# A change to a kernel

A Trainium2 kernel in Tile. Each change is traced through the code before it is run; then its result is given, and at the end why.

## The reference

~~~python
import numpy as np
def setup_inputs():
    batch, heads, seq, dim = 8, 12, 512, 64
    depth = int(np.log2(seq))
    return {
        "Q": np.random.randn(batch, heads, seq, dim).astype(np.float32),
        "K": np.random.randn(batch, heads, seq, dim).astype(np.float32),
        "V": np.random.randn(batch, heads, seq, dim).astype(np.float32),
    }
def reference(Q: np.ndarray, K: np.ndarray, V: np.ndarray) -> np.ndarray:
    batch, heads, seq, dim = Q.shape
    scale = 1.0 / np.sqrt(dim)
    mask = np.zeros((seq, seq))
    for i in range(seq):
        mask[i, i] = 1
        parent = i
        while parent > 0:
            parent = (parent - 1) // 2
            mask[i, parent] = 1
    scores = np.einsum('bhqd,bhkd->bhqk', Q, K) * scale
    scores = scores + (1 - mask) * (-1e9)
    weights = np.exp(scores - np.max(scores, axis=-1, keepdims=True))
    weights = weights / (np.sum(weights, axis=-1, keepdims=True) + 1e-10)
    return np.einsum('bhqk,bhkd->bhqd', weights, V).astype(np.float32)
import numpy as _np_drawn
_drawn = setup_inputs
def setup_inputs():
    _np_drawn.random.seed(105976188)
    return _drawn()
~~~

## The kernel

This version passes the check below.

~~~python
from contextlib import ExitStack
import numpy as np
import ml_dtypes
import concourse.bass as bass
import concourse.tile as tile
from concourse import bass_utils, mybir
from concourse._compat import with_exitstack
CODE = 2048.0
CODE_ROWS = 40
LOADED_ROWS = 48
NOUT = 10
BEHIND = 8
UNITS = (
    ("A", 3), ("B", 3), ("L", 3), ("L", 1), ("A", 0), ("B", 0),
    ("T", 3), ("T", 1), ("T", 0), ("T", 2),
    ("A", 1), ("B", 1), ("L", 0), ("L", 2), ("A", 2), ("B", 2),
)
ROWS = {"T": 0, "L": 32, "A": 64, "B": 96}
TOP = 6
TILE2 = (2, 10, 12, 0)
SELF = (2, 3, 2, 3)
ORDER = (2, 0, 3, 1)
PLACE = (1, 3, 0, 2)
KEY_SLOTS = ((3, 0), (1, 2))
def _nodes(u0):
    return np.concatenate(
        [4 * (ROWS[kind] + np.arange(32)) + t for kind, t in UNITS[u0:u0 + 4]]
    )
def _path(n):
    return [1.0 if c == "1" else -1.0 for c in bin(n + 1)[3:]]
def _mask_codes():
    k1 = np.zeros((64, 128), np.float32)
    q1 = np.zeros((64, 4, 4, 32), np.float32)
    k2 = np.zeros((64, 128), np.float32)
    q2 = np.zeros((64, 4, 4, 32), np.float32)
    def key(codes, row, bits, col, node):
        path = _path(node)
        assert len(path) <= bits
        codes[row:row + len(path), col] = np.array(path) * CODE
        codes[row + bits, col] = -len(path) * CODE
    def query(codes, row, bits, col, node):
        path = _path(node)[:bits]
        codes[(slice(row, row + len(path)),) + col] = path
        codes[(row + bits,) + col] = 1.0
    for c, node in enumerate(_nodes(TOP)):
        key(k1, 0, 7, c, node)
    for t in range(4):
        for c, node in enumerate(_nodes(TILE2[t])):
            key(k2, 10 * t, 9, c, node)
        for p in range(128):
            node = 4 * p + t
            col = (p % 4, PLACE[t], p // 4)
            query(q1, 0, 7, col, node)
            if p >= 32:
                query(q2, 10 * (SELF[t] if p < 64 else t), 9, col, node)
    return np.concatenate([k1, q1.reshape(64, -1), k2, q2.reshape(64, -1)], axis=1)
def _permutations():
    eye = np.eye(128, dtype=np.float32)
    blocks = []
    for block in (0, 1, 0, 2, 3):
        rows = [32 * h + 8 * block + c for c in range(8) for h in range(4)]
        blocks.append(eye[:, rows])
    return np.concatenate([eye] + blocks, axis=1)
@with_exitstack
def kernel_body(
    ctx: ExitStack,
    tc: tile.TileContext,
    Q: bass.AP,
    K: bass.AP,
    V: bass.AP,
    out: bass.AP,
):
    nc = tc.nc
    B, H, S, D = Q.shape
    P = nc.NUM_PARTITIONS
    assert S == 512 and D == 64 and P == 128 and (B * H) % 8 == 0
    scale = float(1.0 / np.sqrt(D))
    NH = B * H
    KB = 8
    GP = KB // 2
    NG = NH // KB
    NP = NG * GP
    fp32 = mybir.dt.float32
    bf16 = mybir.dt.bfloat16
    u32 = mybir.dt.uint32
    AF = mybir.ActivationFunctionType
    ALU = mybir.AluOpType
    Kc = K.rearrange("b h (p s) d -> (b h p) (s d)", s=16)
    Qc = Q.rearrange("b h (p s) d -> (b h p) (s d)", s=16)
    Vr = V.rearrange("b h (p t) d -> p (b h) (t d)", t=4)
    Or = out.rearrange("b h (p t) d -> p (b h) (t d)", t=4)
    perm_dram = nc.inline_tensor(_permutations().astype(ml_dtypes.bfloat16), name="tree_eye")
    code_dram = nc.inline_tensor(
        _mask_codes()[0:LOADED_ROWS].astype(ml_dtypes.bfloat16), name="tree_codes"
    )
    ctx.enter_context(tc.manual_schedule())
    consts = ctx.enter_context(tc.tile_pool(name="consts", bufs=1))
    loads = ctx.enter_context(tc.tile_pool(name="loads", bufs=3))
    beside = ctx.enter_context(tc.tile_pool(name="beside", bufs=2))
    work = ctx.enter_context(tc.tile_pool(name="work", bufs=2))
    etpool = ctx.enter_context(tc.tile_pool(name="etpool", bufs=3))
    small = ctx.enter_context(tc.tile_pool(name="small", bufs=4))
    opool = ctx.enter_context(tc.tile_pool(name="opool", bufs=NOUT))
    psS = ctx.enter_context(tc.tile_pool(name="psS", bufs=1, space=bass.MemoryType.PSUM))
    psT = ctx.enter_context(tc.tile_pool(name="psT", bufs=2, space=bass.MemoryType.PSUM))
    psO = ctx.enter_context(tc.tile_pool(name="psO", bufs=1, space=bass.MemoryType.PSUM))
    ptile = consts.tile([P, 288], bf16)
    codes = consts.tile([P, 1280], bf16)
    first = {name: opool.tile([P, 2, 16, D], fp32, name="of") for name in "KQ"}
    def first_load(eng, name, a):
        src = {"K": Kc, "Q": Qc}[name]
        return eng.dma_start(
            out=first[name][:, a, :, :].rearrange("p s d -> p (s d)"),
            in_=src[P * a:P * a + P, :],
        )
    first_load(nc.sync, "K", 0)
    first_load(nc.scalar, "K", 1)
    nc.sync.dma_start(out=ptile[:, :], in_=perm_dram.ap())
    first_load(nc.scalar, "Q", 1)
    first_load(nc.sync, "Q", 0)
    nc.sync.dma_start(out=codes[0:LOADED_ROWS, :], in_=code_dram.ap())
    eye = ptile[:, 0:128]
    def perm(start):
        return bass.AP(
            ptile.tensor, ptile[:, 128 + 32 * start:129 + 32 * start].offset,
            [list(ptile[:, :].ap[0]), [32 * (3 - start), 2], [1, 64]],
        )
    perms = (perm(1), perm(0))
    k1code = codes[:, 0:128]
    q1code = codes[:, 128:640]
    k2code = codes[:, 640:768]
    q2code = codes[:, 768:1280]
    idle = consts.tile([P, 512], bf16)
    nc.vector.memset(idle[:, :], 0.0)
    warm = small.tile([P, 1], fp32, name="warm")
    nc.vector.memset(warm[:, :], 0.0)
    nc.scalar.activation(out=warm[:, :], in_=warm[:, :], func=AF.Exp, scale=scale)
    NV = 3
    NE = 3
    vts, e2s = [], []
    for n in range(NE):
        e2_n = consts.tile([P, 2, 4, 128], bf16, name=f"e2_{n}")
        nc.vector.memset(e2_n[:, :, :, 0:32], 0.0)
        e2s.append(e2_n)
    for n in range(NV):
        vt_n = consts.tile([P, KB, 5, D + 2], bf16, name=f"vt{n}")
        nc.vector.memset(vt_n[:, :, :, D:D + 1], 1.0)
        vts.append(vt_n)
    ksts, qsts, vsts, kbs, qbs, kts, qts = {}, {}, {}, {}, {}, {}, {}
    pss, obs, ets, ofs = {}, {}, {}, {}
    def load_coarse(kept, name, src, g):
        kept[g] = loads.tile([P, 2, 16, D], bf16, name=name)
        rows = src[32 * KB * g:32 * KB * (g + 1), :]
        return nc.gpsimd.dma_start(
            out=kept[g][:, :, :, :].rearrange("p a s d -> p a (s d)"),
            in_=rows.rearrange("(a r) c -> r a c", a=2),
        )
    def load_k(g):
        return load_coarse(ksts, "kst", Kc, g)
    def load_q(g):
        return load_coarse(qsts, "qst", Qc, g)
    def load_v(g):
        vsts[g] = loads.tile([P, KB, 4, D], bf16, name="vst")
        return nc.gpsimd.dma_start(
            out=vsts[g][:, :, :, :].rearrange("p h t d -> p h (t d)"),
            in_=Vr[:, KB * g:KB * (g + 1), :],
        )
    def put_beside(copy, g, name, halves=(0, 2)):
        kept, out = {"K": (ksts, kbs), "Q": (qsts, qbs)}[name]
        if g not in out:
            out[g] = beside.tile([P, 16, 2, D], bf16, name=name + "b")
        lo, hi = halves
        dst = out[g][:, :, lo:hi, :].rearrange("p s a d -> p a s d")
        if g == 0:
            return copy(out=dst, in_=first[name][:, lo:hi, :, :])
        copy(out=dst, in_=kept[g][:, lo:hi, :, :])
    def spread(copy, g, part):
        vt, vst = vts[g % NV][:, :, :, :].bitcast(u32), vsts[g][:, :, :, :].bitcast(u32)
        w = D // 2
        if part < 4:
            tile0, slot, step = ((1, 3, -3), (1, 1, 1), (2, 0, 3), (2, 2, -1))[part]
            src = vst[32:64, :, slot, :]
            src = bass.AP(
                src.tensor, src.offset, [list(src.ap[0]), list(src.ap[1]), [step * w, 2], [1, w]]
            )
            dst = vt[32 * part:32 * part + 32, :, tile0:tile0 + 3:2, 0:w]
        elif part < 6:
            r = part - 4
            src = vst[64:128, :, 1 - r:4 - r:2, :]
            dst = vt[64 * r:64 * r + 64, :, 2 - r:5 - r:2, 0:w]
        else:
            j = part - 6
            src = vst[0:32, :, UNITS[TOP + j][1], :]
            dst = vt[32 * j:32 * j + 32, :, 0, 0:w]
        return copy(out=dst, in_=src)
    def transpose(g, j):
        if j < 2:
            ps = psT.tile([P, 8, 8, 4, 4], bf16, name="pt")
            for b, t in enumerate(KEY_SLOTS[j]):
                for k in range(4):
                    nc.tensor.transpose(
                        out=ps[:, 4 * b:4 * b + 4, :, k, :].rearrange("p u c h -> p (u c) h"),
                        in_=kbs[g][:, 4 * k + t, :, :].rearrange("p a d -> p (a d)"),
                        identity=perms[b],
                    )
        else:
            ps = psT.tile([P, 2, 4, 4, 32], bf16, name="pt")
            for kk in range(2):
                for t in range(4):
                    nc.tensor.transpose(
                        out=ps[:, kk, :, PLACE[t], :],
                        in_=qbs[g][:, 4 * (2 * (j - 2) + kk) + t, :, :].rearrange("p a d -> p (a d)"),
                        identity=eye,
                    )
        pss[g, j] = ps
    def evac(g, j):
        ps = pss.pop((g, j))
        if j < 2:
            if j == 0:
                kts[g] = work.tile([P, 16, 128], bf16, name="kt")
            src = ps[:, :, :, :, :].rearrange("p (x u) c k h -> p x u (c k h)", x=2)
            base = kts[g][:, :, :]
            def dst(first_unit, x, y):
                return bass.AP(
                    base.tensor, base[:, first_unit:first_unit + 1, :].offset,
                    [list(base.ap[0]), [128 * x, 2], [128 * y, 2], [1, 128]],
                )
            nc.vector.tensor_copy(out=dst((0, 10)[j], 4, 1), in_=src[:, :, 2:4, :])
            nc.vector.tensor_copy(out=dst((2, 3)[j], 6, 4), in_=src[:, :, 0:2, :])
        else:
            if j == 2:
                qts[g] = work.tile([P, 4, 4, 128], bf16, name="qt")
            nc.vector.tensor_copy(
                out=qts[g][:, 2 * (j - 2):2 * (j - 1), :, :].rearrange("p k h n -> p (k h n)"),
                in_=ps[:, :, :, :, :].rearrange("p k h t c -> p (k h t c)"),
            )
    def keys(i, a, u):
        g, x = divmod(i, GP)
        return kts[g][64 * a:64 * a + 64, :, :].rearrange("p u (j h) -> p (u j) h", h=4)[
            :, 32 * u:32 * u + 128, x
        ]
    def queries(i, a, lo, hi):
        g, x = divmod(i, GP)
        return qts[g][64 * a:64 * a + 64, :, x, lo // 4:hi // 4]
    def columns(whole, lo, hi):
        return whole.rearrange("p (k n) -> p k n", k=4)[:, :, lo // 4:hi // 4]
    def scores1(i):
        sp = psS.tile([P, 2, 512], fp32, name="s1")
        for a in range(2):
            rows = slice(64 * a, 64 * a + CODE_ROWS)
            nc.tensor.matmul(
                out=sp[:, a, :], lhsT=k1code[rows, :], rhs=q1code[rows, :], start=True, stop=False
            )
        for a in range(2):
            nc.tensor.matmul(
                out=columns(sp[:, a, :], 0, 512), lhsT=keys(i, a, TOP),
                rhs=queries(i, a, 0, 512), start=False, stop=True,
            )
        et = etpool.tile([P, 2, 4, 128], bf16, name="e1")
        nc.scalar.activation(
            out=et[:, :, :, :].rearrange("p a t (c k) -> p a (t c) k", k=4),
            in_=sp[:, :, :].rearrange("p a (k n) -> p a n k", k=4),
            func=AF.Exp, scale=scale,
        )
        ets[i] = et
    def scores2(i):
        sp = psS.tile([P, 2, 512], fp32, name="s2")
        for a in range(2):
            rows = slice(64 * a, 64 * a + CODE_ROWS)
            nc.tensor.matmul(
                out=columns(sp[:, a, :], 32, 512), lhsT=k2code[rows, :],
                rhs=columns(q2code[rows, :], 32, 512), start=True, stop=False,
            )
        for t, lo, hi in ((2, 32, 192), (0, 192, 256), (3, 288, 448), (1, 448, 512)):
            for a in range(2):
                nc.tensor.matmul(
                    out=columns(sp[:, a, :], lo, hi), lhsT=keys(i, a, TILE2[t]),
                    rhs=queries(i, a, lo, hi), start=False, stop=t == 1,
                )
        e2 = e2s[i % NE]
        src = sp[:, :, :].rearrange("p a (k t c) -> p a t c k", k=4, t=4)
        for a in range(2):
            nc.scalar.activation(
                out=e2[:, a, :, 32:128].rearrange("p t (c k) -> p t c k", k=4),
                in_=src[:, a, :, 8:32, :], func=AF.Exp, scale=scale,
            )
    def values(i):
        g, x = divmod(i, GP)
        if i < NP - 1:
            obs[i] = ob = psO.tile([P, 2, 512], fp32, name="ob")
        else:
            obs[i] = ob = psS.tile([P, 2, 512], fp32, name="s1")
        e1, e2, vt = ets.pop(i), e2s[i % NE], vts[g % NV]
        def product(e, a, t, tile_v, lo=0, hi=128, **flags):
            nc.tensor.matmul(
                out=ob[lo:hi, a, 65 * t:65 * t + 65],
                lhsT=e[:, a, PLACE[t], lo:hi],
                rhs=vt[:, GP * a + x, tile_v, 0:D + 1],
                **flags,
            )
        def halves(a):
            for t in (0, 1):
                product(e2, a, t, 1 + SELF[t], 0, 64, start=False, stop=t == 1)
                product(e2, a, t, 1 + t, 64, 128, start=False, stop=t == 1)
        for a in range(2):
            for t in range(4):
                product(e1, a, t, 0, start=t == 0, stop=False)
            for t in (2, 3):
                product(e2, a, t, 1 + t, start=False, stop=False)
            if i == NP - 1:
                halves(a)
        if i < NP - 1:
            for a in range(2):
                halves(a)
    def norm(i):
        g, x = divmod(i, GP)
        if x == 0:
            ofs[g] = opool.tile([P, 2, GP, 4, D], fp32, name="of")
        o4 = obs.pop(i)[:, :, 0:260].rearrange("p a (t c) -> p a t c", c=D + 1)
        rec = small.tile([P, 2, 4, 1], fp32, name="rec")
        for a, n in ((0, 2),) if i < NP - 1 else ((0, 1), (1, 1)):
            nc.vector.reciprocal(out=rec[:, a:a + n, :, :], in_=o4[:, a:a + n, :, D:D + 1])
            nc.vector.tensor_tensor(
                out=ofs[g][:, a:a + n, x, :, :],
                in0=o4[:, a:a + n, :, 0:D],
                in1=rec[:, a:a + n, :, :].to_broadcast([P, n, 4, D]),
                op=ALU.mult,
            )
    def store(eng, g, a):
        h = KB * g + GP * a
        return eng.dma_start(
            out=Or[:, h:h + GP, :],
            in_=ofs[g][:, a, :, :, :].rearrange("p h t d -> p h (t d)"),
        )
    def store_pair(eng, i, a=0, n=2):
        g, x = divmod(i, GP)
        h = KB * g + GP * a + x
        return eng.dma_start(
            out=Or[:, h:h + GP * (n - 1) + 1:GP, :],
            in_=ofs[g][:, a:a + n, x, :, :].rearrange("p h t d -> p h (t d)"),
        )
    def spread_all(copy, g, parts):
        for part in parts:
            spread(copy, g, part)
    def pool_program():
        yield -1, load_v, 0
        for g in (1, 2):
            yield -1, load_k, g
            yield -1, load_q, g
            yield -1, load_v, g
        yield -1, load_k, 3
        yield -1, load_q, 3
        yield -1, spread_pool, 0
        stored = 0
        for g in range(1, NG):
            yield 4 * g - 8, beside_q, g
            yield 4 * g - 8, spread_pool, g
            if g + 2 < NG:
                yield 4 * g - 3, load_v, g + 2
            if g + 3 < NG:
                yield 4 * g - 3, load_k, g + 3
                yield 4 * g - 3, load_q, g + 3
            while stored < g + 3 - BEHIND:
                for a in range(2):
                    yield 4 * stored + 5, store, (stored, a)
                stored += 1
        for g in range(stored, NG - 1):
            for a in range(2):
                yield 4 * g + 5, store, (g, a)
        for x in range(3):
            yield NP - 3 + x, store_pair, NP - 4 + x
    def beside_q(g):
        put_beside(nc.gpsimd.tensor_copy, g, "Q")
    POOL_PARTS = (6, 7, 8, 9, 4, 5)
    VECTOR_PARTS = (0, 1, 2, 3)
    def spread_pool(g):
        spread_all(nc.gpsimd.tensor_copy, g, POOL_PARTS if g else ())
    program = list(pool_program())
    def pool(i):
        while program and program[0][0] <= i:
            _, f, g = program.pop(0)
            if f is store:
                f(nc.gpsimd, *g)
            elif f is store_pair:
                f(nc.gpsimd, g)
            else:
                f(g)
    def spin(name, n):
        pool, tile_name = (psS, "s1") if name == "s1" else (psO, "ob")
        tile = pool.tile([P, 2, 512], fp32, name=tile_name)
        for _ in range(n):
            nc.tensor.matmul(
                out=tile[:, 0, :], lhsT=idle[:, 0:128], rhs=idle[:, :], start=True, stop=True
            )
    def turn_of(g, j):
        early = {1: (2, 3, 3, 3), 2: (5, 6, 7, 7), 3: (9, 10, 11, 11), 4: (12, 13, 14, 15)}
        return early[g][j] if g in early else 4 * (g - 1) + j
    def beside_turn(g):
        return {1: 1, 2: 4, 3: 8, 4: 11}.get(g, 4 * (g - 1) - 1)
    def spread_turns(g):
        return {0: (0, 0, 0, 0), 1: (4, 4, 4, 4)}.get(g, tuple(4 * g - 3 + n for n in range(4)))
    pool(-1)
    spin("s1", 12)
    for lo, copy in ((0, nc.vector.tensor_copy), (1, nc.scalar.copy)):
        put_beside(copy, 0, "K", (lo, lo + 1))
    for lo, copy in ((1, nc.scalar.copy), (0, nc.vector.tensor_copy)):
        put_beside(copy, 0, "Q", (lo, lo + 1))
    nc.scalar.copy(out=codes[64:64 + CODE_ROWS, :], in_=codes[0:CODE_ROWS, :])
    for j in range(4):
        transpose(0, j)
        evac(0, j)
    for i in range(NP + 1):
        if i < NP:
            scores1(i)
            scores2(i)
        steps = [(g, j) for g in range(1, NG) for j in range(4) if turn_of(g, j) == i]
        for n, (g, j) in enumerate(steps):
            transpose(g, j)
            evac(g, j)
            if n == 0 and i >= 1:
                values(i - 1)
                norm(i - 1)
        if not steps and i >= 1:
            values(i - 1)
            norm(i - 1)
        if i == 0:
            spread_all(nc.scalar.copy, 0, (4, 5))
            spread_all(nc.vector.tensor_copy, 0, (6, 7, 8, 9, 0, 1, 2, 3))
        for g in range(1, NG):
            for part, turn in zip(VECTOR_PARTS, spread_turns(g)):
                if turn == i:
                    spread(nc.vector.tensor_copy, g, part)
            if beside_turn(g) == i:
                put_beside(nc.vector.tensor_copy, g, "K")
        pool(i)
    assert not program
    store_pair(nc.sync, NP - 1, 0, 1)
    store_pair(nc.scalar, NP - 1, 1, 1)
_INS = ['Q', 'K', 'V']
_OUTS = [((8, 12, 512, 64), 'float32')]
def kernel(**inputs):
    import numpy as _np
    import concourse.bacc as _bacc
    import concourse.tile as _tile
    from concourse import mybir as _mybir
    from concourse.bass_utils import run_bass_kernel_spmd as _run
    nc = _bacc.Bacc("TRN2", target_bir_lowering=False, num_devices=1)
    arrays, args = {}, []
    for name in _INS:
        a = _np.ascontiguousarray(inputs[name])
        if a.dtype.kind in "iu":
            a = a.astype(_np.int64)
        arrays[f"in_{name}_dram"] = a
        args.append(nc.dram_tensor(f"in_{name}_dram", a.shape, _mybir.dt.from_np(a.dtype), kind="ExternalInput").ap())
    for i, (shape, dtype) in enumerate(_OUTS):
        dt = _mybir.dt.from_np(_np.dtype(dtype))
        args.append(nc.dram_tensor(f"out_{i}_dram", shape, dt, kind="ExternalOutput").ap())
    with _tile.TileContext(nc) as tc:
        kernel_body(tc, *args)
    r = _run(nc, [arrays], core_ids=[0])
    got = tuple(r.results[0][f"out_{i}_dram"] for i in range(len(_OUTS)))
    return got[0]
~~~

## The check

Each version is built for the chip and then run in the instruction-level simulator with its race detector on. The run must end, and the outputs must be finite and agree with the reference within bounds. A version can fail by a data race, a semaphore race, a deadlock, NaN or inf, wrong values, a read of memory that it has not written, or a refusal by the build. The simulator fills memory that was never written with NaN and refuses most reads of bytes that still belong to an earlier tile. Tile gives a tile its slot at its first write; tiles of one tag take their slots in the order in which the code first writes them, while other ready work may be reordered; a deadlock over slots is found when the kernel is built.

## Change 1, to the kernel above

~~~diff
--- before.py
+++ after.py
@@ -96,7 +96,6 @@
     ctx.enter_context(tc.manual_schedule())
     consts = ctx.enter_context(tc.tile_pool(name="consts", bufs=1))
     loads = ctx.enter_context(tc.tile_pool(name="loads", bufs=3))
-    beside = ctx.enter_context(tc.tile_pool(name="beside", bufs=2))
     work = ctx.enter_context(tc.tile_pool(name="work", bufs=2))
     etpool = ctx.enter_context(tc.tile_pool(name="etpool", bufs=3))
     small = ctx.enter_context(tc.tile_pool(name="small", bufs=4))
@@ -146,7 +145,7 @@
         vt_n = consts.tile([P, KB, 5, D + 2], bf16, name=f"vt{n}")
         nc.vector.memset(vt_n[:, :, :, D:D + 1], 1.0)
         vts.append(vt_n)
-    ksts, qsts, vsts, kbs, qbs, kts, qts = {}, {}, {}, {}, {}, {}, {}
+    ksts, qsts, vsts, kts, qts = {}, {}, {}, {}, {}
     pss, obs, ets, ofs = {}, {}, {}, {}
     def load_coarse(kept, name, src, g):
         kept[g] = loads.tile([P, 2, 16, D], bf16, name=name)
@@ -165,15 +164,11 @@
             out=vsts[g][:, :, :, :].rearrange("p h t d -> p h (t d)"),
             in_=Vr[:, KB * g:KB * (g + 1), :],
         )
-    def put_beside(copy, g, name, halves=(0, 2)):
-        kept, out = {"K": (ksts, kbs), "Q": (qsts, qbs)}[name]
-        if g not in out:
-            out[g] = beside.tile([P, 16, 2, D], bf16, name=name + "b")
-        lo, hi = halves
-        dst = out[g][:, :, lo:hi, :].rearrange("p s a d -> p a s d")
-        if g == 0:
-            return copy(out=dst, in_=first[name][:, lo:hi, :, :])
-        copy(out=dst, in_=kept[g][:, lo:hi, :, :])
+    def cast_first(copy, name, a):
+        kept = {"K": ksts, "Q": qsts}[name]
+        if 0 not in kept:
+            kept[0] = loads.tile([P, 2, 16, D], bf16, name=name.lower() + "st")
+        copy(out=kept[0][:, a, :, :], in_=first[name][:, a, :, :])
     def spread(copy, g, part):
         vt, vst = vts[g % NV][:, :, :, :].bitcast(u32), vsts[g][:, :, :, :].bitcast(u32)
         w = D // 2
@@ -198,20 +193,23 @@
             ps = psT.tile([P, 8, 8, 4, 4], bf16, name="pt")
             for b, t in enumerate(KEY_SLOTS[j]):
                 for k in range(4):
-                    nc.tensor.transpose(
-                        out=ps[:, 4 * b:4 * b + 4, :, k, :].rearrange("p u c h -> p (u c) h"),
-                        in_=kbs[g][:, 4 * k + t, :, :].rearrange("p a d -> p (a d)"),
-                        identity=perms[b],
-                    )
+                    for a in range(2):
+                        half = slice(64 * a, 64 * a + 64)
+                        nc.tensor.transpose(
+                            out=ps[half, 4 * b:4 * b + 4, :, k, :].rearrange("p u c h -> p (u c) h"),
+                            in_=ksts[g][:, a, 4 * k + t, :],
+                            identity=perms[b],
+                        )
         else:
             ps = psT.tile([P, 2, 4, 4, 32], bf16, name="pt")
             for kk in range(2):
                 for t in range(4):
-                    nc.tensor.transpose(
-                        out=ps[:, kk, :, PLACE[t], :],
-                        in_=qbs[g][:, 4 * (2 * (j - 2) + kk) + t, :, :].rearrange("p a d -> p (a d)"),
-                        identity=eye,
-                    )
+                    for a in range(2):
+                        nc.tensor.transpose(
+                            out=ps[64 * a:64 * a + 64, kk, :, PLACE[t], :],
+                            in_=qsts[g][:, a, 4 * (2 * (j - 2) + kk) + t, :],
+                            identity=eye,
+                        )
         pss[g, j] = ps
     def evac(g, j):
         ps = pss.pop((g, j))
@@ -353,7 +351,6 @@
         yield -1, spread_pool, 0
         stored = 0
         for g in range(1, NG):
-            yield 4 * g - 8, beside_q, g
             yield 4 * g - 8, spread_pool, g
             if g + 2 < NG:
                 yield 4 * g - 3, load_v, g + 2
@@ -369,10 +366,8 @@
                 yield 4 * g + 5, store, (g, a)
         for x in range(3):
             yield NP - 3 + x, store_pair, NP - 4 + x
-    def beside_q(g):
-        put_beside(nc.gpsimd.tensor_copy, g, "Q")
-    POOL_PARTS = (6, 7, 8, 9, 4, 5)
-    VECTOR_PARTS = (0, 1, 2, 3)
+    POOL_PARTS = (6, 7, 8, 9, 4, 5, 3)
+    VECTOR_PARTS = (0, 1, 2)
     def spread_pool(g):
         spread_all(nc.gpsimd.tensor_copy, g, POOL_PARTS if g else ())
     program = list(pool_program())
@@ -393,22 +388,25 @@
                 out=tile[:, 0, :], lhsT=idle[:, 0:128], rhs=idle[:, :], start=True, stop=True
             )
     def turn_of(g, j):
-        early = {1: (2, 3, 3, 3), 2: (5, 6, 7, 7), 3: (9, 10, 11, 11), 4: (12, 13, 14, 15)}
-        return early[g][j] if g in early else 4 * (g - 1) + j
-    def beside_turn(g):
-        return {1: 1, 2: 4, 3: 8, 4: 11}.get(g, 4 * (g - 1) - 1)
+        early = {1: (2, 2, 3, 3), 2: (5, 6, 6, 7), 3: (9, 10, 10, 11), 4: (12, 13, 13, 14)}
+        return early[g][j] if g in early else 4 * (g - 1) + j - 1
     def spread_turns(g):
-        return {0: (0, 0, 0, 0), 1: (4, 4, 4, 4)}.get(g, tuple(4 * g - 3 + n for n in range(4)))
+        return {0: (0, 0, 0), 1: (4, 4, 4)}.get(g, tuple(4 * g - 3 + n for n in range(3)))
     pool(-1)
     spin("s1", 12)
-    for lo, copy in ((0, nc.vector.tensor_copy), (1, nc.scalar.copy)):
-        put_beside(copy, 0, "K", (lo, lo + 1))
-    for lo, copy in ((1, nc.scalar.copy), (0, nc.vector.tensor_copy)):
-        put_beside(copy, 0, "Q", (lo, lo + 1))
-    nc.scalar.copy(out=codes[64:64 + CODE_ROWS, :], in_=codes[0:CODE_ROWS, :])
-    for j in range(4):
+    cast_first(nc.vector.tensor_copy, "K", 0)
+    cast_first(nc.scalar.copy, "K", 1)
+    for j in range(2):
         transpose(0, j)
         evac(0, j)
+    spin("s1", 7)
+    nc.scalar.copy(out=codes[64:64 + CODE_ROWS, :], in_=codes[0:CODE_ROWS, :])
+    cast_first(nc.scalar.copy, "Q", 1)
+    cast_first(nc.vector.tensor_copy, "Q", 0)
+    for j in range(2, 4):
+        transpose(0, j)
+        evac(0, j)
+    spin("ob", 2)
     for i in range(NP + 1):
         if i < NP:
             scores1(i)
@@ -426,12 +424,11 @@
         if i == 0:
             spread_all(nc.scalar.copy, 0, (4, 5))
             spread_all(nc.vector.tensor_copy, 0, (6, 7, 8, 9, 0, 1, 2, 3))
+            spin("ob", 4)
         for g in range(1, NG):
             for part, turn in zip(VECTOR_PARTS, spread_turns(g)):
                 if turn == i:
                     spread(nc.vector.tensor_copy, g, part)
-            if beside_turn(g) == i:
-                put_beside(nc.vector.tensor_copy, g, "K")
         pool(i)
     assert not program
     store_pair(nc.sync, NP - 1, 0, 1)
~~~

### Trace

1. The diff, hunk by hunk.
 - The `beside` pool (tags `Kb`, `Qb`) is removed; `loads` stays at `bufs=3`.
 - The dicts `kbs` and `qbs` go.
 - `put_beside` becomes `cast_first`, which allocates from `loads` under the name `name.lower() + "st"`, that is `kst` or `qst`.
 - `transpose` reads `ksts[g]` and `qsts[g]` directly, with two 64-column transposes in place of one of 128 columns, into partitions 0-63 and 64-127 of `pt`.
 - The pool program loses `beside_q`; part 3 of `spread` moves from VectorE to GpSimd.
 - `turn_of` and `spread_turns` change, and `beside_turn` goes.
 - The prologue is reordered, with spins on `s1` and `ob` added.
 - `spin("ob", 4)` is added at i = 0, and the K calls of `put_beside` inside the loop go.

2. Pool removal and names. Nothing printed still uses `beside`, `kbs`, `qbs`, `put_beside` or `beside_turn` after the diff. SBUF per partition: the four `beside` slots of 16·2·64·2 = 4096 B are freed, and `loads` keeps three tags of three slots. No space question remains.

3. The transposes. `in_=ksts[g][:, a, 4 * k + t, :]` is [128, 64], so the result has 64 partitions by 128 columns. `out=ps[half, 4 * b:4 * b + 4, :, k, :]` as `p (u c) h` is 64 × 32 × 4, which matches the 128 columns of `perms[b]` (2 × 64). The u step is 128 elements and c is 8 steps of 16, so the merge holds. Start partitions are 0 and 64, both legal column positions. Innermost runs are 4 bf16 for keys and 32 for queries, at even offsets, so each pair fills an aligned word, as the Trainium skill's PSUM page requires of a 2-byte transpose. Does the a = 1 transpose disturb a = 0? They occupy different quadrants, and clearing has_written changes no data. Row d of half a lands at partition 64a + d, exactly where the old `(a d)` flattening put it. The values agree.

4. `spread` part 3 on GpSimd. It is SBUF to SBUF, partitions 32-63 to 96-127, a move of the kind parts 6 to 9 already make on that engine. For g = 4, `spread_pool` comes at turn 4·4 − 8 = 8. Slot `vts[1]` was last read by `values(7)`, which is written in turn 8 before `pool(8)`, so the write-after-read is tracked. VectorE keeps parts 0 to 2 for g ≥ 1, and group 0 still lists 4, 5 and 6-9, 0-3. All ten parts are covered.

5. Turns. For g = 11, `turn_of` gives 39, 40, 41, 42, ahead of `scores1(44)`. For g = 1 the turns are 2, 2, 3, 3, ahead of turn 4. For g = 5 they are 15 to 18, ahead of turn 20. Every (g, j) has a turn of at least 2, so none is lost.

6. PSUM. `s1`, `s2` and `ob` take two banks each, and `pt` is 1024 bf16 = 2 KiB, one bank in each of two slots. That is 8 banks, unchanged. The spins take existing tags and fully write the columns they touch; nothing reads them. At i = 0 no `values` runs, so `ob` is free for the spin.

7. Slots of `kst`. Who holds the three slots when `cast_first` writes? The prologue still reads `pool(-1)`, then `spin("s1", 12)`, then `cast_first(nc.vector.tensor_copy, "K", 0)`. The program's loads at −1 are `load_v 0`; then `for g in (1, 2):` with `load_k`, `load_q`, `load_v`; then `yield -1, load_k, 3` and `yield -1, load_q, 3`. The diff leaves these lines alone. Entries after them run until `yield 4 * g - 3` for g = 1, which is 1 and stops `pool(-1)`; it adds no K load.
 So `kst` is first written in the order g = 1, g = 2, g = 3, then g = 0. Group 0 is the fourth tile of a tag with three slots. In the old code group 0 lived in the `Kb` tile, and `kst` was never asked for a fourth slot this early.

8. Can a slot come free before group 0 needs it? Tile 0 takes the slot of `ksts[1]`, which is released after its last reader. The readers are now `transpose(1, 0)` and `transpose(1, 1)`, both in turn 2. The old reader, the K `put_beside` of turn 1, is gone.
 Those transposes write `pt` tiles. Tag `pt` has two slots and its tiles are first written in code order: (0,0), (0,1), (0,2), (0,3), then (1,0). The first write of (0,0) is a transpose with `in_=ksts[0][:, a, 4 * k + t, :]`, which needs the cast.
 The chain closes: cast of K group 0 → slot of `ksts[1]` → `transpose(1, 0)` and `transpose(1, 1)` → `pt` order after (0,0) → `transpose(0, 0)` → cast of K group 0.

9. Can reordering break the cycle? Groups 2 and 3 of `kst` are read later still, at turns 5, 6 and 9, 10, so their slots do not help. Moving the cast ahead of the loads would alter the order of first writes in tag `kst`, which is the code's order. Moving `transpose(1, 0)` ahead would alter the order in `pt`; under `tc.manual_schedule()` there is even less freedom. The name match is exact: `"K".lower() + "st"` is `kst`, the same as `load_k` passes, and both come from `loads`.

10. Queries show the same shape. `qst` is written for g = 1, 2, 3 by `load_q`, then for g = 0 by `cast_first(nc.scalar.copy, "Q", 1)`. `qsts[1]` is freed only by `transpose(1, 2)` and `transpose(1, 3)`, which follow (0, 2) and (0, 3) in `pt`. A second cycle of the same kind stands there.

11. Weighing. Operand shapes, banks, turns and value layout hold. The slot cycle on `kst` does not depend on timing and is met at the first cast of the prologue, before any score. No data race or wrong value can precede it, since the deadlock over slots is found at build. The forecast is a deadlock, the `qst` cycle being a second instance.

Verdict before the run: it deadlocks (chance of passing: 4 in 100).

### Result

The version deadlocked.

~~~text
DeadlockException: Deadlock detected!
Tile kst_149 (needed by I-151, InstTensorCopy from kernel.py::171) is waiting for a slot of tag 'kst' (without tag= or offset=, a tile's tag is its name) of pool 'loads' (bufs=3); all of that tag's slots are held by kst_113, kst_119, kst_125.
Tile vst_323 (needed by I-324, InstDMACopy from kernel.py::163) is waiting for a slot of tag 'vst' (without tag= or offset=, a tile's tag is its name) of pool 'loads' (bufs=3); all of that tag's slots are held by vst_111, vst_117, vst_123.
If the tiles on a line above must be live at the same time, raise bufs= for their tag or give some of them another tag.
  line 455, in kernel: with _tile.TileContext(nc) as tc:
~~~

## Trying a fix

Steps 7 and 8 found it: kst_149, needed by I-151, is group 0's cast, and kst_113, kst_119, kst_125 are groups 1 to 3. Step 10's qst takes the same cure; vst_323 waits for spreads queued behind the cast. Group 0 needs its own storage.

~~~diff
--- before.py
+++ after.py
@@ -168,5 +168,5 @@
         kept = {"K": ksts, "Q": qsts}[name]
         if 0 not in kept:
-            kept[0] = loads.tile([P, 2, 16, D], bf16, name=name.lower() + "st")
+            kept[0] = consts.tile([P, 2, 16, D], bf16, name=name.lower() + "st0")
         copy(out=kept[0][:, a, :, :], in_=first[name][:, a, :, :])
     def spread(copy, g, part):
~~~

Tags kst0 and qst0 in consts have one tile each, so neither cast waits for a slot. They add 8192 bytes per partition, half of what the beside pool freed. A risk remains: load_k and load_q of group 4 in turn 1 wait for transposes of turns 2 and 3. Those need nothing queued behind these loads on GpSimd, so no cycle should follow; groups 5 and 6 behave likewise. Chance of passing: 82 in 100.

The patched version passed the check.

The run confirms that with `kst0` and `qst0` in `consts` the deadlock is gone and values hold; the patched version was not run on a chip. The patch cures the fault without adding order, and keeps all of the change but 8192 bytes per partition of the freed space. The code shows another place: `bufs=4` for `loads`, at 12288 bytes, not run. The `qst` half was not tested alone.

## Why change 1 failed

The deciding rule is printed with the check: a slot is given at a tile's first write, and tiles of one tag are first written in code order. A fourth tile therefore waits for the last reader of an earlier one, and here that reader stands behind the fourth tile's own reader in the order of `pt`.

In the first kernel, `load_k` of group 3 at -1 was harmless because group 0 was cast into the `Kb` tile.

On a chip. The build stops while the instructions are being ordered, so no program exists and nothing reaches a chip.

The trace in hindsight. The forecast was right. Step 7 decided it by listing the writes of `kst` before the cast, and step 8 closed the cycle. Step 4 is false in "`spread_pool` comes at turn 4·4 − 8 = 8": `pool` pops in order, and group 3's entries at 4·3 − 3 = 9 stand ahead, so it runs in `pool(9)`, still after `values(7)`. Step 9's "even less freedom" under `tc.manual_schedule()` is a guess about the builder. Step 10's `qst` cycle follows from the code, but the message prints no `qst` line; the patched version moves that tile too, so no run shows it alone. The trace missed the `vst` wait.

To carry over. When a change moves a tile into a tag that prefetches already use, list that tag's first writes in code order against `bufs`. If the added tile, or one written after it, is past the slots, check whether the last use that frees the slot it waits for must itself follow something that needs that tile.
